# Two-layer conditioned trunk with attention and convolution branches and gated feed-forward

A Trainium2 kernel in Tile, and a series of changes to it. Each change is traced through the code, then its result is given.

For each of two layers the kernel projects normalised tokens, runs grouped-query and neighbourhood attention with a convolution branch beside them, merges the gated branches, and ends with a gated feed-forward block. Most matrix products run on the tensor engine over weights and activations that are split into a high and a low F32R part. PSUM is shared out by tag, with `ps=(3, 2, 2, 1)` slots for "mm", "s", "t" and "o", and most SBUF activations take one of the 31 `unit` slots. Tile's dependency tracking orders the engines, and inside `tc.manual_schedule(engines={PE})` the PE instructions keep the order in which the code writes them. In those stretches `weave` interleaves several matmul groups and calls hooks that issue the norm of a token segment between matmul steps.

## The inputs

The reference program's inputs, by name, type and shape:

~~~text
x: float32 [1, 512, 1024]
c: float32 [1, 1024]
ctx: float32 [1, 256, 1024]
c_ctx: float32 [1024]
w_mod: float32 [2, 1024, 6144]
b_mod: float32 [2, 6144]
norm1_g: float32 [2, 1024]
norm2_g: float32 [2, 1024]
w_in: float32 [2, 1024, 6400]
conv_w: float32 [2, 31, 512]
conv_b: float32 [2, 512]
conv_ln_g: float32 [2, 512]
conv_ln_b: float32 [2, 512]
w_conv_out: float32 [2, 512, 1024]
na_rpb: float32 [2, 8, 15, 31]
w_na_out: float32 [2, 512, 1024]
q_norm_g: float32 [2, 64]
k_norm_g: float32 [2, 64]
w_gqa_out: float32 [2, 512, 1024]
w_out: float32 [2, 1024, 1024]
w_ffn_in: float32 [2, 1024, 5632]
w_ffn_out: float32 [2, 2816, 1024]
final_g: float32 [1024]
~~~

## The kernel

This version passes the check below. Parts that the changes do not touch are left out, as marked.

~~~python
from contextlib import ExitStack
import concourse.bass as bass
import concourse.tile as tile
from concourse import mybir
from concourse._compat import with_exitstack
from concourse.masks import make_identity
F32 = mybir.dt.float32
F32R = mybir.dt.float32r
AF = mybir.ActivationFunctionType
ALU = mybir.AluOpType
AX = mybir.AxisListType
PSUM = bass.MemoryType.PSUM
DRAM = bass.MemoryType.DRAM
PE = mybir.EngineType.PE
SP = mybir.EngineType.SP
P = 128
DEPTH = 2
D = 1024
KT = D // P
SEQ = 512
CTX = 256
TOK = SEQ + CTX
EPS = 1e-6
NEG = -1e30
NPRE = 3
SKEW = 3
NHID = 22
HID_CHUNKS = ((0, 8), (8, 7), (15, 7))
TAPS = 31
PAD = 15
TUNE = dict(nu=31, hid=14, ahead=0, ps=(3, 2, 2, 1), rb=2, seq="g0 v0 k0 b5 g1 q0 v1 b5 g2 s0 v2 s1 b5 g3 s2 v3 q1 b15 s3", ub=6, mp=False, bgp=1.2, gp=(4, 4, 4, 4), wb=3, hk=((2, 5), (5, 11), (3, 6), (6, 12), (2, 5)), pl=1, ev=(2, 1))
V_N1, V_N2, V_CB, V_LG, V_LB, V_CW, V_BM = 0, 8, 16, 20, 24, 28, 152
V_LAYER = 200
V_FINAL = DEPTH * V_LAYER
NVEC = V_FINAL + 8
def f32(ap):
    return ap.bitcast(F32)
@with_exitstack
def trunk(es: ExitStack, tc: tile.TileContext, xin, cvec, vecs, gq, rope, wmod_s, wmod_r, w_in, w_gqa,
          rpb, w_br, w_out, w_fi, w_fo, out):
    nc = tc.nc
    act, dve, pool, pe, dma = nc.scalar, nc.vector, nc.gpsimd, nc.tensor, nc.sync
    cp = es.enter_context(tc.tile_pool(name="const", bufs=1))
    mp = es.enter_context(tc.tile_pool(name="main", bufs=1))
    dp = es.enter_context(tc.tile_pool(name="spill", bufs=1, space=DRAM))
    pp = es.enter_context(tc.tile_pool(name="psum", bufs=1, space=PSUM))
    NU = TUNE["nu"]
    def unit(name, dt=F32):
        return mp.tile([P, TOK], dt, tag="u", bufs=NU, name=name)
    def wide(name, dt=F32):
        return mp.tile([P, 816], dt, tag="U", bufs=6, name=name)
    def small(name, n):
        return mp.tile([P, n], F32, tag="sm%d" % n, bufs=8, name=name)
    PS_BUFS = dict(zip(("mm", "s", "t", "o"), TUNE["ps"]))
    def psum(tag, name):
        return pp.tile([P, 512], F32, tag=tag, bufs=PS_BUFS[tag], name=name)
    turn = [0]
    def psum_any(name):
        turn[0] += 1
        return psum(("mm", "s", "mm", "s", "s")[turn[0] % 5], name)
    ident = cp.tile([P, P], F32, name="ident")
    make_identity(nc, ident)
    ones = cp.tile([P, P], F32, name="ones")
    dve.memset(ones, 1.0)
    mhalf = cp.tile([P, 24], F32, name="mhalf")
    dve.memset(mhalf, -0.5)
    cT = cp.tile([P, KT, 2], F32, name="cT")
    dma.dma_start(cT, cvec)
    vec = cp.tile([P, NVEC], F32, name="vec")
    dma.dma_start(vec, vecs)
    cs = cp.tile([P, KT, 2], F32, name="cs")
    cth = cp.tile([P, KT, 2], F32, name="cth")
# ... lines 73 to 75 left out
    cs4 = cp.tile([P, KT, 4], F32R, name="cs4")
    dve.tensor_copy(cs4[:, :, 0:2], cs)
    dve.tensor_sub(cs4[:, :, 2:4], cs, f32(cs4[:, :, 0:2]))
    cs0 = cp.tile([P, KT, 4], F32, name="cs0")
    dve.memset(cs0, 0.0)
    dve.tensor_copy(cs0[:, :, 0:2], cs)
    sel = cp.tile([4, 2], F32, name="sel")
    dve.tensor_add(sel, ident[0:4, 0:2], ident[0:4, 2:4])
    mods = [cp.tile([P, 48, 2], F32, name="mods%d" % l) for l in range(DEPTH)]
    scl1 = [cp.tile([P, KT, 2], F32, name="scl1_%d" % l) for l in range(DEPTH)]
    scl2 = [cp.tile([P, KT, 2], F32, name="scl2_%d" % l) for l in range(DEPTH)]
    hlb = cp.tile([P, DEPTH * 4], F32, name="hlb")
# ... lines 88 to 90 left out
    xd = dp.tile([KT, P, TOK], F32, name="xd")
    gd = [dp.tile([24, P, TOK], F32, name="gd%d" % l) for l in range(DEPTH)]
    od = [dp.tile([8, P, TOK], F32, name="od%d" % l) for l in range(DEPTH)]
    def lv(l, off, n=1):
        b = l * V_LAYER + off
        return vec[:, b:b + n]
    last_lo = [None]
    def load_w(src, n):
        raw = mp.tile([P, 1024], F32, tag="wraw", bufs=TUNE["rb"], name="wraw")
        dma.dma_start(raw[:, :n], src)
        hi = mp.tile([P, 1024], F32R, tag="whi", bufs=TUNE["wb"], name="whi")
        lo = mp.tile([P, 1024], F32R, tag="wlo", bufs=TUNE["wb"], name="wlo")
        act.copy(hi[:, :n], raw[:, :n])
        last_lo[0] = dve.tensor_sub(lo[:, :n], raw[:, :n], f32(hi[:, :n])).ins
        return hi, lo
    def load_wk(src, k):
        hi, lo = load_w(src, k * P)
        return (hi[:, :k * P].rearrange("p (k f) -> p k f", k=k),
                lo[:, :k * P].rearrange("p (k f) -> p k f", k=k))
    def group_steps(ps, wk, ah, al, c0, c1):
        n = len(ah)
        i = 0
        for k in range(n):
# ... lines 114 to 116 left out
            yield 3 * (c1 - c0)
    def drain(steps):
        for _ in steps:
            pass
    def group(*args):
        drain(group_steps(*args))
    def mods_start(sp, blk):
        st = {}
        def load(kk):
            raw = sp.tile([P, 1024], F32, tag="sraw", bufs=6, name="sraw")
            dma.dma_start(raw, wmod_s[blk, kk])
            st[kk] = [(cs0, raw)]
            if kk % 2 == 1:
                hi = sp.tile([P, 1024], F32R, tag="shi", bufs=3, name="shi")
                lo = sp.tile([P, 1024], F32R, tag="slo", bufs=3, name="slo")
                act.copy(hi, raw)
                dve.tensor_sub(lo, raw, f32(hi))
                st[kk] = [(cs4, hi), (cs4, lo)]
        def mul(kk):
            if kk == 0:
                st["ps"] = psum("mm", "mps")
            for i in range(2):
                k = kk * 2 + i
                for j, (c, w) in enumerate(st[kk]):
                    pe.matmul(st["ps"][0:4, :], c[:, k, :], w[:, i * 512:i * 512 + 512],
                              start=k + j == 0, stop=k == KT - 1 and j == 1)
        def fin():
            row = sp.tile([4, 512], F32, tag="srow", bufs=2, name="srow")
            act.copy(row, st["ps"][0:4, :])
            po = psum("t", "mpo")
            for i in range(4):
                pe.matmul(po[:, 2 * i:2 * i + 2], row[:, i * P:i * P + P], sel, start=True, stop=True)
            f0 = blk * 4
            dve.tensor_tensor(mods[0][:, f0:f0 + 4, :], po[:, 0:8].rearrange("p (i v) -> p i v", v=2),
                              lv(0, V_BM + f0, 4).unsqueeze(2).broadcast_to([P, 4, 2]), ALU.add)
            if blk >= 2:
                f = f0 - 8
                for v in range(2):
                    dve.scalar_tensor_tensor(scl1[0][:, f:f + 4, v], mods[0][:, 8 + f:12 + f, v], 1.0,
                                             lv(0, V_N1 + f, 4), ALU.add, ALU.mult)
        return load, mul, fin
    def mods_rest(rp, l, blk, nv=2, on_pool=False):
        st = {}
        def piece(k):
            raw = rp.tile([P, 512], F32, tag="mraw", bufs=2, name="mraw")
            dma.dma_start(raw, wmod_r[l, blk, k])
            if k == 0:
                st["a"] = mp.tile([P, 2, 512], F32, tag="macc", bufs=1, name="macc")
            a = st["a"]
            for v in range(nv):
                c = cs[:, k, v:v + 1]
                if on_pool:
                    if k == 0:
                        pool.tensor_scalar(a[:, v, :], raw, c, 1.0, ALU.mult, ALU.mult)
                    else:
                        t = rp.tile([P, 512], F32, tag="mtmp", bufs=1, name="mtmp")
                        pool.tensor_scalar(t, raw, c, 1.0, ALU.mult, ALU.mult)
                        pool.tensor_add(a[:, v, :], a[:, v, :], t)
                elif k == 0:
                    dve.tensor_scalar(a[:, v, :], raw, c, None, ALU.mult)
                else:
                    dve.scalar_tensor_tensor(a[:, v, :], raw, c, a[:, v, :], ALU.mult, ALU.add)
        def fin():
            ps = psum("t", "mps")
            a = st["a"]
            for i in range(4):
                for v in range(nv):
                    c = i * 2 + v
                    pe.matmul(ps[:, c:c + 1], a[:, v, i * P:(i + 1) * P], ones[:, 0:1], start=True, stop=True)
            f0 = blk * 4
            dve.tensor_tensor(mods[l][:, f0:f0 + 4, 0:nv],
                              ps[:, 0:8].rearrange("p (i v) -> p i v", v=2)[:, :, 0:nv],
                              lv(l, V_BM + f0, 4).unsqueeze(2).broadcast_to([P, 4, nv]), ALU.add)
        return [lambda k=k: piece(k) for k in range(KT)] + [None, None, fin]
    def make_scale(dst, l, goff, m0, nv=2):
        for v in range(nv):
            dve.scalar_tensor_tensor(dst[:, :, v], mods[l][:, m0:m0 + 8, v], 1.0, lv(l, goff, 8),
                                     ALU.add, ALU.mult)
    def col_power(acc, offs, scale, name):
        n = len(offs)
        ps = psum("t", "ss")
        for j, o in enumerate(offs):
            pe.matmul(ps[:, j:j + 1], acc[:, o:o + P], ones[:, 0:1], start=True, stop=True)
        return power(ps, n, scale, name)
    def power(ps, n, scale, name):
        v = small(name + "v", 24)
        dve.tensor_scalar(v[:, :n], ps[:, :n], scale, EPS, ALU.mult, ALU.add)
        r = small(name + "r", 24)
        pool.tensor_tensor(r[:, :n], v[:, :n], mhalf[:, :n], ALU.pow)
        return r
    def bcast_diag(r, n):
        dg = unit("dg")
        dve.tensor_tensor(dg[:, :n * P].rearrange("p (n t) -> p n t", t=P),
                          ident.unsqueeze(1).broadcast_to([P, n, P]),
                          r[:, :n].unsqueeze(2).broadcast_to([P, n, P]), ALU.mult)
        return dg
# ... lines 213 to 220 left out
    def bcast_cols(r, n, tag, name):
        return bcast_mm(bcast_diag(r, n), n, tag, name)
    def square_acc(xt, acc, f, c0, c1):
        if f == 0:
            act.activation(acc[:, c0:c1], xt[:, c0:c1], AF.Square)
        else:
            sq = unit("sq")
            act.activation(sq[:, c0:c1], xt[:, c0:c1], AF.Square)
            dve.tensor_add(acc[:, c0:c1], acc[:, c0:c1], sq[:, c0:c1])
    def seg_sums(acc, c0, c1):
        return col_power(acc, [c0 + j * P for j in range((c1 - c0) // P)], 1.0 / D, "n")
    def norm_seg(xts, r, seg, l, scl, m0, H):
        c0, c1, v = seg
        ps = bcast_cols(r, (c1 - c0) // P, "s", "nbc")[0][0]
        for k in range(KT):
            yield
            t = unit("nt")
            if len(H[0]) <= k:
                H[0].append(unit("hh", F32R))
                H[1].append(unit("hl", F32R))
            h, lo = H[0][k], H[1][k]
            dve.scalar_tensor_tensor(t[:, c0:c1], xts[k][:, c0:c1], scl[:, k, v:v + 1], ps[:, :c1 - c0],
                                     ALU.mult, ALU.mult)
            sh = mods[l][:, m0 + k, v:v + 1]
            if k % 4 < TUNE["pl"]:
                act.activation(h[:, c0:c1], t[:, c0:c1], AF.Identity, bias=sh)
                dve.scalar_tensor_tensor(lo[:, c0:c1], t[:, c0:c1], sh, f32(h[:, c0:c1]), ALU.add, ALU.subtract)
            else:
                act.activation(t[:, c0:c1], t[:, c0:c1], AF.Identity, bias=sh)
                act.copy(h[:, c0:c1], t[:, c0:c1])
                pool.tensor_sub(lo[:, c0:c1], t[:, c0:c1], f32(h[:, c0:c1]))
    active = []
    def pump(n):
        while n > 0 and active:
            if next(active[0], 0) == 0:
                active.pop(0)
            n -= 1
    def pump_all():
        while active:
            pump(1)
    def weave(gens, hooks, every=1):
        live, n = list(gens), 0
        while live:
            live = [g for g in live if next(g, None) is not None]
            if n in hooks:
                hooks[n]()
            elif n % every == 0:
                pump(1)
            n += 1
        return {a - n: h for a, h in hooks.items() if a >= n}
    def begin(steps):
        active.append(steps)
        pump(1)
    def skewed_out(segs, T, load, mul, done, norms):
        s0, s1 = segs
        whole = [s1, s0] if s0[2] != s1[2] else [(0, T, 0)]
        n0 = KT - SKEW
        wks = {}
        for f in range(n0):
            wk = load(f)
            for q in whole:
                drain(mul(f, wk, q))
                done(f, q)
        for f in range(n0, KT):
            wks[f] = load(f)
            drain(mul(f, wks[f], s0))
            done(f, s0)
        at = TUNE["hk"][0 if s1[1] - s1[0] == SEQ else 1]
        hooks = {a: h for a, h in zip(at, norms[0])}
        for f in range(n0, KT):
            hooks = weave([mul(f, wks[f], s1)], hooks, TUNE["ev"][0 if s1[1] - s1[0] == SEQ else 1])
            done(f, s1)
        pump_all()
    def ranges(T):
        return [(c0, min(c0 + 512, T)) for c0 in range(0, T, 512)]
    BOTH = [(0, SEQ, 0), (SEQ, TOK, 1)]
    w2_first = []
    with (tc.tile_pool(name="start", bufs=1) as sp,
# ... lines 299 to 301 left out
        xts = []
        blks = [mods_start(sp, blk) for blk in (0, 2, 1, 3)]
        def load_x(f):
            xt = unit("x0")
            dma.dma_start(xt, xin[f])
            square_acc(xt, acc, f, 0, TOK)
            xts.append(xt)
# ... lines 309 to 319 left out
        H = [], []
        def xr_part(k, eng):
            xr[k] = unit("xr")
            eng.tensor_mul(xr[k], xts[k], rb)
# ... lines 324 to 336 left out
        kv0 = [psum(q, "gq") for q in ("mm", "s", "s", "mm", "mm", "o")]
        def kv_part(k0):
            for k in range(k0, k0 + 4):
                wh, wl = w2_first[k // 4]
# ... lines 341 to 365 left out
    for l in range(DEPTH):
        last = l == DEPTH - 1
        TQ = SEQ if last else TOK
        NTQ = TQ // P
        segs = [(0, 256, 0), (256, SEQ, 0)] if last else [(SEQ, TOK, 1), (0, SEQ, 0)]
        bg = []
        def bg_step(n, after=None):
            with tc.issue_after(after or last_lo[0]):
                while n > 0 and bg:
                    b = bg.pop(0)
                    if b is None:
                        return
                    b()
                    n -= 1
        def bg_all():
            while bg:
                bg_step(len(bg))
        hh, hl = H
        mrg = {}
        def load_branch(sl):
            yield 0
            h, lo, o = unit("aoh", F32R), unit("aol", F32R), unit("aor")
            dma.dma_start(o[:, :TQ], od[l][sl - 4, :, :TQ])
            act.copy(h[:, :TQ], o[:, :TQ])
            dve.tensor_sub(lo[:, :TQ], o[:, :TQ], f32(h[:, :TQ]))
            mrg["o", sl] = (h, lo)
        def branch(f, b):
            fp, fi = f // 2, f % 2
            if fi == 0 or ("w", fp, b) not in mrg:
                mrg["w", fp, b] = load_wk(w_br[l, b, fp], 8)
            w = mrg["w", fp, b]
            if b == 0:
                mrg["y", f] = unit("ys")
            y = mrg["y", f]
            tg = unit("tg")
            dma.dma_start(tg[:, :TQ], gd[l][b * 8 + f, :, :TQ])
            wk = (w[0][:, fi * 4:fi * 4 + 4, :], w[1][:, fi * 4:fi * 4 + 4, :])
            src = [mrg["o", b * 4 + k] for k in range(4)]
            for c0, c1 in ranges(TQ):
                ps = psum_any("br")
                yield from group_steps(ps, wk, [q[0] for q in src], [q[1] for q in src], c0, c1)
                if b == 0:
                    dve.scalar_tensor_tensor(y[:, c0:c1], tg[:, c0:c1], 1.0, ps[:, :c1 - c0], ALU.add, ALU.mult)
                else:
                    dve.scalar_tensor_tensor(tg[:, c0:c1], tg[:, c0:c1], 1.0, ps[:, :c1 - c0], ALU.add, ALU.mult)
                    pool.tensor_add(y[:, c0:c1], y[:, c0:c1], tg[:, c0:c1])
        with tc.tile_pool(name="att%d" % l, bufs=1) as ap:
            FIRST = ("mm", "s", "s", "mm", "s")
            def load_gqa(ch):
                return [load_w(w_gqa[l, ch, i], 1024) for i in range(2)]
            def gqa_steps(ps, w2, t):
                i = 0
                for k in range(KT):
                    wh, wl = w2[k // 4]
                    o = (k % 4) * 256
                    for a, w in ((hh, wh), (hh, wl), (hl, wh)):
                        pe.matmul(ps[:, :256], a[k][:, t * P:(t + 1) * P], w[:, o:o + 256],
                                  start=i == 0, stop=i == 3 * KT - 1)
                        i += 1
                    yield 3 * 256
            if l:
                w2 = load_gqa(2)
                kv0 = [psum(q, "gq") for q in ("mm", "mm", "mm", "s", "o", "t")]
                hooks = weave([gqa_steps(kv0[t], w2, t) for t in (4, 5)], {a: h for a, h in zip(TUNE["hk"][4], norms[1])})
                for a in sorted(hooks):
                    hooks[a]()
                pump_all()
                weave([gqa_steps(kv0[t], w2, t) for t in range(4)], {})
                manual.__exit__(None, None, None)
            gt = ap.tile([P, 4, 64], F32, tag="gt", bufs=1, name="gt")
# ... lines 436 to 440 left out
            for i, sc in ((0, 0.125), (2, 1.0)):
                tb = unit("rtab")
                tv = tb.rearrange("p (t z d) -> p t z d", t=6, z=2)
                for z in range(2):
                    g = gt[:, i + z, :].unsqueeze(1).broadcast_to([P, 6, 64])
                    dve.scalar_tensor_tensor(tv[:, :, z, :], rr[:, :, z, :], sc, g, ALU.mult, ALU.mult)
                tabs.append(tv)
            def rope_norm(raw, tok0, ntok, nh, tab):
                n = ntok * nh
                sq = unit("rsq")
                act.activation(sq[:, :n * 64], raw[:, :n * 64], AF.Square)
                ss = small("rss", 24)
                dve.tensor_reduce(ss[:, :n], sq[:, :n * 64].rearrange("p (n d) -> p n d", d=64), AX.X, ALU.add)
                dve.tensor_scalar(ss[:, :n], ss[:, :n], 1.0 / 64, EPS, ALU.mult, ALU.add)
                r = small("rr", 24)
                pool.tensor_tensor(r[:, :n], ss[:, :n], mhalf[:, :n], ALU.pow)
                rv = raw.rearrange("p (n d) -> p n d", d=64)
                dve.tensor_tensor(rv, rv, r[:, :n].unsqueeze(2).broadcast_to([P, n, 64]), ALU.mult)
                r4 = raw.rearrange("p (t h d) -> p t h d", t=ntok, h=nh)
                tb = unit("rtb")
                t4 = tb[:, :n * 64].rearrange("p (t h d) -> p t h d", t=ntok, h=nh)
                nlat = 0
                for t in range(ntok):
# ... lines 464 to 469 left out
                    for s in range(2):
                        dve.tensor_tensor(
                            y5[:, :, :, s, :], x5[:, :, :, 1 - s, :],
                            s5[:, :, s, :].unsqueeze(1).broadcast_to([P, nh, 2, 16]), ALU.mult)
                for t in range(ntok):
                    cc = tab[:, tok0 + t, 0, :].unsqueeze(1).broadcast_to([P, nh, 64])
                    dve.tensor_tensor(r4[:, t], r4[:, t], cc, ALU.mult)
                if nlat:
                    w = nlat * nh * 64
                    dve.tensor_add(raw[:, :w], raw[:, :w], tb[:, :w])
            def split2(ps, hi, lo, c0, c1, scale=None):
                n = c1 - c0
                if scale is None:
                    act.copy(hi[:, c0:c1], ps[:, :n])
                    dve.tensor_sub(lo[:, c0:c1], ps[:, :n], f32(hi[:, c0:c1]))
                else:
                    act.activation(hi[:, c0:c1], ps[:, :n], AF.Copy, scale=scale)
                    dve.scalar_tensor_tensor(lo[:, c0:c1], ps[:, :n], scale, f32(hi[:, c0:c1]),
                                             ALU.mult, ALU.subtract)
            def stack_q(hi, lo, T):
                res = []
# ... lines 491 to 527 left out
            def turn_k():
                gk.extend(stack_k(*transpose_pair(lambda t: kraw[:, t * P:(t + 1) * P], TOK, "s")))
            gq_st = {}
            plan = []
            def next_w():
                while len(plan) > 0 and len(ready) < 2:
                    ready.append(plan.pop(0)())
                return ready.pop(0)
# ... lines 536 to 538 left out
                def tok(t):
                    if t == 0:
                        gq_st["w"] = load_gqa(ch) if ch == 0 else next_w()
                        gq_st["raw"] = [unit("qraw") for _ in range(2)]
                    ps = psum(FIRST[t % 5] if ch == 0 else "mm", "gq")
                    yield from gqa_steps(ps, gq_st["w"], t)
                    act.copy(gq_st["raw"][t // 3][:, (t % 3) * 256:(t % 3) * 256 + 256], ps[:, :256])
                def fin():
                    raw = gq_st["raw"]
                    if NTQ == 4:
                        rope_norm(raw[0], 0, 3, 4, tabs[0])
                        rope_norm_q1(raw[1])
                    else:
                        for i in range(2):
                            rope_norm(raw[i], 3 * i, 3, 4, tabs[0])
                def turn_pair(pr):
                    yield 0
                    raw = gq_st["raw"]
                    hi, lo = transpose_pair(
                        lambda t: raw[t // 3][:, (t % 3) * 256 + pr * P:(t % 3) * 256 + pr * P + P], TQ,
                        "s" if ch == 0 else "mm")
                    gq_st[ch * 2 + pr] = stack_q(hi, lo, TQ)
                def rope_norm_q1(raw1):
                    rope_norm(raw1[:, 0:256], 3, 1, 4, tabs[0])
                def tok_fin(t):
                    yield from tok(t)
                    if t == NTQ - 1:
                        fin()
# ... lines 567 to 571 left out
            UW = TQ + 2 * PAD + (0 if last else PAD)
            YW = UW - 2 * PAD
            utiles, ytiles = [], []
            def utile(name):
                return wide(name)[:, :UW]
# ... lines 577 to 623 left out
            def ln_mean():
                s = utile("lns")
                dve.tensor_add(s[:, :YW], ytiles[0][:, :YW], ytiles[1][:, :YW])
                dve.tensor_add(s[:, :YW], s[:, :YW], ytiles[2][:, :YW])
                dve.tensor_add(s[:, :YW], s[:, :YW], ytiles[3][:, :YW])
                ln["s"] = s
# ... lines 630 to 637 left out
            def ln_mean3():
                ln["mean"] = ln_bcast(ln["m"], "lnmb")
# ... lines 640 to 649 left out
            def unit_sq():
                if "sq" not in ln:
                    ln["sq"] = ln["mean2"] = utile("lnsq")
                return ln["sq"]
            def ln_rstd():
                ln["r"] = bcast_diag(col_power(ln["ss"], offs, 1.0 / 512, "ln"), len(offs))
            def ln_rstd2():
                ln["rb"] = ln_bcast(ln["r"], "lnrb")
            def ln_out(j):
                y = ytiles[j]
                b = lv(l, V_LB + j)
                dve.scalar_tensor_tensor(y[:, :YW], y[:, :YW], lv(l, V_LG + j), ln["rb"][:, :YW],
                                         ALU.mult, ALU.mult)
                th = utile("lnth")
                act.activation(th[:, :YW], y[:, :YW], AF.Tanh, bias=hlb[:, l * 4 + j:l * 4 + j + 1], scale=0.5)
                dve.tensor_scalar(y[:, :YW], y[:, :YW], b, 0.5, ALU.add, ALU.mult)
                dve.scalar_tensor_tensor(y[:, :YW], th[:, :YW], 1.0, y[:, :YW], ALU.add, ALU.mult)
                h = wide("ch", F32R)
                lo = unit("cl", F32R)
                src = y[:, 0:SEQ].rearrange("p (r h c) -> p h r c", r=8, h=8)
                def v4(t):
                    return t[:, 0:SEQ].rearrange("p (h r c) -> p h r c", h=8, r=8)
                act.copy(v4(h), src)
                dve.tensor_tensor(v4(lo), src, v4(f32(h)), ALU.subtract)
                if not last:
                    act.copy(h[:, SEQ:TOK], y[:, SEQ + PAD:YW])
                    dve.tensor_sub(lo[:, SEQ:TOK], y[:, SEQ + PAD:YW], f32(h[:, SEQ:TOK]))
                mrg["o", j] = (h, lo)
            for j in range(4):
                bg += [lambda j=j, t=t: conv_taps(j, t) for t in range(TAPS)]
            bg += [ln_mean, None, ln_mean2, None, ln_mean3]
            bg += [lambda j=j: ln_center(j) for j in range(4)] + [None, ln_rstd, None, None, ln_rstd2]
            bg += [lambda j=j: ln_out(j) for j in range(4)]
            if l == 0:
                more = []
                for blk in range(4, 10):
                    more += mods_rest(ap, 0, blk, on_pool=TUNE["mp"])
                more.append(lambda: make_scale(scl2[0], 0, V_N2, 32))
                nb, nm_ = len(bg), len(more)
                for i in range(nm_ - 1, -1, -1):
                    bg.insert((i + 1) * nb // nm_, more[i])
            na_st = {}
            def na_pair(p):
                st = {}
                def q_part(r):
                    if r[0] == 0:
                        st["w"] = next_w()
                        st["hi"], st["lo"] = unit("nqh", F32R), unit("nql", F32R)
                    ps = psum("mm", "nq")
                    yield from group_steps(ps, st["w"], hh, hl, *r)
                    split2(ps, st["hi"], st["lo"], *r, scale=0.125)
                    if r[1] == TQ:
# ... lines 702 to 711 left out
                def v_part(r):
                    if r[0] == 0:
                        st["w"] = next_w()
                        st["v"] = unit("nvf")
                    ps = psum("mm", "nv")
                    yield from group_steps(ps, st["w"], hh, hl, *r)
                    act.copy(st["v"][:, r[0]:r[1]], ps[:, :r[1] - r[0]])
# ... lines 719 to 731 left out
                vt = [lambda s=s: v_turn(s) for s in ((0, 128, 256), (384, 512, 640), (64, 192, 320))]
                def steps(part, w, T):
                    return [(r, (lambda: load_wk(w_in[l, w], KT)) if r[0] == 0 else None, part) for r in ranges(T)]
                return (steps(k_part, 12 + p, TOK) + steps(q_part, 8 + p, TQ), steps(v_part, 16 + p, TOK), vt)
            def gate(g):
                st = {}
                def part(r):
# ... lines 739 to 742 left out
                    t = ap.tile([P, 512], F32, tag="gtan", bufs=2, name="gtan")
                    act.activation(t[:, :r[1] - r[0]], ps[:, :r[1] - r[0]], AF.Tanh, scale=0.5)
                    dma.dma_start(gd[l][g, :, r[0]:r[1]], t[:, :r[1] - r[0]])
                def first():
                    return load_wk(w_in[l, 20 + g], KT)
                return [(r, first if r[0] == 0 else None, part) for r in ranges(TQ)]
            st_o = {}
            def unit_s(u, qi):
                K = u["k"]
                for qt in (u["qt"][qi],):
                    qc = slice(qt * P, qt * P + P)
                    pt = ap.tile([P, TOK], F32, tag="p", bufs=4, name="pt")
                    sm = small("sm", 4)
                    nm = small("nm", 4)
                    Q = u["q"]
                    def score(o, k0, k1):
                        pe.matmul(o, Q[:, qc], K[0][:, k0:k1], start=True, stop=False)
                        pe.matmul(o, Q[:, qc], K[1][:, k0:k1], start=False, stop=True)
# ... lines 761 to 796 left out
            def unit_t(u, qi):
                nk = u["w"] // P
                if qi == 0:
                    u["pT"] = [ap.tile([P, 1536], F32R, tag="pT", bufs=3, name=n)[:, :2 * nk * P].rearrange(
# ... lines 801 to 812 left out
            def unit_v(u):
# ... lines 814 to 834 left out
                if u["new"]:
                    st_o["o"] = ap.tile([P, TOK], F32, tag="oe", bufs=2, name="oe")
# ... lines 837 to 839 left out
                tmp = ap.tile([P, 512], F32, tag="oh", bufs=1, name="oh")
# ... lines 841 to 861 left out
                def get(u):
                    kv = p // 2
                    u["q"] = gq_st[p][sub]
                    u["k"] = gk[kv]
                    k0 = 4 if u["kind"] == "ctx" else 0
                    u["v"] = lambda k: gv[(k + k0) // 3][:, (k + k0) % 3, kv]
                    u["h"] = kv
                return get
            bias_st = {}
            def na_get(p, sub):
                def get(u):
# ... lines 873 to 881 left out
                    if u["jp"] == 0:
                        bias_st["b"] = ap.tile([P, 3, 256], F32, tag="bias", bufs=2, name="bias")
# ... lines 884 to 888 left out
            fills = []
            def add(steps, label=None):
                for q in steps:
                    if isinstance(q, tuple):
                        r, w, part = q
                        if w is not None:
                            plan.append(w)
                        q = lambda r=r, part=part: part(r)
                    fills.append(q)
                if label is not None:
                    need[label] = len(fills)
# ... lines 900 to 920 left out
            for p in range(4):
                qk, vp, vt = na_pair(p)
                b = a + TUNE["gp"][p] * ng // 48
                gs = gates[a:b]
                a = b
                add(qk, "na%d" % p)
                add(vp)
                for i in range(3):
                    add(gs[i:i + 1])
                    add(vt[i:i + 1])
                need["nv%d" % p] = len(fills)
                add(gs[3:])
            add(gates[a:])
            att_fills = len(fills)
            for sl in (8, 9, 10, 11):
                add([lambda sl=sl: load_branch(sl)])
            for b in (0, 2):
                for f in range(NPRE):
                    add([lambda f=f, b=b: branch(f, b)])
            done, cur, spent, bg0 = [0], [None], [0], [0]
            cols = 3 * KT * (24 * TQ + NTQ * 256 + 4 * (TQ + 2 * TOK)) + 4 * 9 * P
            nu = len(units)
            def advance():
                if cur[0] is None:
                    if done[0] == len(fills):
                        return None
                    cur[0] = fills[done[0]]()
# ... lines 948 to 955 left out
            def fill_to(n):
                while done[0] < n:
                    advance()
            def pull(cols):
                while spent[0] < cols:
                    if advance() is None:
                        return
            AHEAD = TUNE["ahead"]
# ... lines 964 to 971 left out
            with tc.manual_schedule(engines={PE}):
# ... lines 973 to 987 left out
                for i, u in enumerate(units):
# ... lines 989 to 995 left out
                    pull(a + 3 * b // 4)
                    if u["slot"] < 8 and u["kind"] == "na":
                        fill_to(need["nv%d" % (u["slot"] - 4)])
                    unit_v(u)
                    pull(a + b)
                    start(i + 2, 1)
                    if i == nu - 4:
                        fill_to(att_fills)
                        bg_all()
                fill_to(len(fills))
        with tc.tile_pool(name="mrg%d" % l, bufs=1) as gp:
            for sl in (4, 5, 6):
                drain(load_branch(sl))
            yh, yl = [], []
            for f in range(KT):
                for b in ((1,) if f < NPRE else (0, 2, 1)):
                    drain(branch(f, b))
                y = mrg["y", f]
                h = gp.tile([P, TOK], F32R, tag="yhl", bufs=16, name="yh")
                lo = gp.tile([P, TOK], F32R, tag="yhl", bufs=16, name="yl")
                act.activation(h[:, :TQ], y[:, :TQ], AF.Copy, scale=0.5)
                dve.scalar_tensor_tensor(lo[:, :TQ], y[:, :TQ], 0.5, f32(h[:, :TQ]), ALU.mult, ALU.subtract)
                yh.append(h)
                yl.append(lo)
            xts = [unit("xn") for _ in range(KT)]
            acc = unit("acc")
            H = [], []
            NL, XT, AC = l, xts, acc
            def load_o(f):
                return load_wk(w_out[l, f], KT)
            def mul_o(f, wk, seg):
                c0, c1, _ = seg
                xo = mrg["xo", f, c0] = gp.tile([P, SEQ], F32, tag="xo", bufs=2, name="xo")
                dma.dma_start(xo[:, :c1 - c0], xin[f, :, c0:c1] if l == 0 else xd[f, :, c0:c1])
                ps = mrg["po", f, c0] = psum_any("wo")
                yield from group_steps(ps, wk, yh, yl, c0, c1)
            def done_o(f, seg):
                c0, c1, v = seg
                dve.scalar_tensor_tensor(XT[f][:, c0:c1], mrg["po", f, c0][:, :c1 - c0], mods[l][:, 16 + f, v:v + 1],
                                         mrg["xo", f, c0][:, :c1 - c0], ALU.mult, ALU.add)
                square_acc(XT[f], AC, f, c0, c1)
            def norms_of(segs, scl, m0, nl):
                res = []
                for q in segs:
                    st = {}
                    res.append((lambda q=q, st=st: st.update(r=seg_sums(AC, q[0], q[1])),
                                lambda q=q, st=st: begin(norm_seg(XT, st["r"], q, nl, scl, m0, H))))
                return res
            manual = tc.manual_schedule(engines={PE})
            manual.__enter__()
            norms = norms_of(segs, scl2[l], 24, l)
            skewed_out(segs, TQ, load_o, mul_o, done_o, norms)
        hh, hl = H
        with tc.tile_pool(name="ffn%d" % l, bufs=1) as fp_:
            if not last:
                for blk in (10, 11):
                    bg += mods_rest(fp_, 0, blk)
                for blk in range(10):
                    bg += mods_rest(fp_, 1, blk, 2 if blk < 4 else 1)
                    if blk == 3:
                        bg.append(lambda: make_scale(scl1[1], 1, V_N1, 8))
                    if blk == 9:
                        bg.append(lambda: make_scale(scl2[1], 1, V_N2, 32, 1))
            else:
# ... lines 1060 to 1063 left out
            def hidden(i):
                if i not in hid:
                    hid[i] = dict(sg=fp_.tile([P, TOK], F32, tag="sg", bufs=2, name="sg"),
                                  h=fp_.tile([P, TOK], F32R, tag="hid", bufs=TUNE["hid"], name="hidh"),
                                  lo=wide("hidl", F32R) if i % 2 else
                                  fp_.tile([P, TOK], F32R, tag="hid", bufs=TUNE["hid"], name="hidl"))
                return hid[i]
            def gate_f(i, c0, c1, tag=None):
                d = hidden(i)
                if "wg" not in d:
                    d["wg"] = load_wk(w_fi[l, i, 0], KT)
                ps = psum(tag, "fg") if tag else psum_any("fg")
                yield from group_steps(ps, d["wg"], hh, hl, c0, c1)
                act.activation(d["sg"][:, c0:c1], ps[:, :c1 - c0], AF.Silu)
            def up_f(i, c0, c1, tag=None):
                d = hidden(i)
                if "wu" not in d:
                    d["wu"] = load_wk(w_fi[l, i, 1], KT)
                ps = psum(tag, "fu") if tag else psum_any("fu")
                yield from group_steps(ps, d["wu"], hh, hl, c0, c1)
                sg, h, lo = d["sg"], d["h"], d["lo"]
                dve.tensor_mul(sg[:, c0:c1], ps[:, :c1 - c0], sg[:, c0:c1])
                act.copy(h[:, c0:c1], sg[:, c0:c1])
                d["done"] = dve.tensor_sub(lo[:, c0:c1], sg[:, c0:c1], f32(h[:, c0:c1])).ins
            def load_f(f):
                wk = load_wk(w_fo[l, f, :, k0:k0 + nk, :], nk)
                bg_step(-(-len(bg) // max(1, slots[0])))
                slots[0] -= 1
                return wk
            def mul_f(f, wk, seg):
                c0, c1, _ = seg
                ps = mrg["pf", f, c0] = psum_any("fo")
                yield from group_steps(ps, wk, gh, gl, c0, c1)
            def done_f(f, seg):
                c0, c1, v = seg
                dve.scalar_tensor_tensor(XT[f][:, c0:c1], mrg["pf", f, c0][:, :c1 - c0], mods[l][:, 40 + f, v:v + 1],
                                         XT[f][:, c0:c1], ALU.mult, ALU.add)
                if lastc:
                    square_acc(XT[f], AC, f, c0, c1)
                    if not last and v == 0:
                        dma.dma_start(xd[f, :, c0:c1], XT[f][:, c0:c1])
            for ci, (k0, nk) in enumerate(HID_CHUNKS):
                lastc = ci == len(HID_CHUNKS) - 1
                if ci == 0:
                    (c0, c1, _), (d0, d1, _) = segs
                    hooks = {a: h for a, h in zip(TUNE["hk"][3 if last else 2], norms[1])}
                    hooks = weave([gate_f(0, c0, c1, "o"), up_f(0, c0, c1, "s")], hooks)
                    weave([gate_f(1, c0, c1, "t")], hooks)
                    pump_all()
                    weave([gate_f(0, d0, d1, "mm"), up_f(0, d0, d1, "mm"), gate_f(1, d0, d1, "mm")], {})
                    manual.__exit__(None, None, None)
                    for c0, c1 in ranges(TQ):
                        drain(up_f(1, c0, c1))
                for i in range(k0, k0 + nk):
                    if i >= 2:
                        for c0, c1 in ranges(TQ):
                            drain(gate_f(i, c0, c1))
                        for c0, c1 in ranges(TQ):
                            drain(up_f(i, c0, c1))
                    if i >= 1:
                        bg_step(-(-3 * len(bg) // max(1, slots[0])), hid[i]["done"])
                    slots[0] -= 3
                gh = [hid[i]["h"] for i in range(k0, k0 + nk)]
                gl = [hid[i]["lo"] for i in range(k0, k0 + nk)]
                if not lastc:
                    for f in range(KT):
                        wk = load_f(f)
                        for v, (c0, c1) in enumerate(ranges(TQ)):
                            drain(mul_f(f, wk, (c0, c1, v)))
                            done_f(f, (c0, c1, v))
                    continue
                AC = unit("acc")
                bg_all()
                H = [], []
                manual = tc.manual_schedule(engines={PE})
                manual.__enter__()
                if not last:
                    norms = norms_of(segs, scl1[1], 0, 1)
                else:
                    def final(q, st):
                        c0, c1, _ = q
                        ps = bcast_cols(st["r"], (c1 - c0) // P, "s", "fbc")[0][0]
                        for k in range(KT):
                            yield
                            o = unit("of")
                            dve.scalar_tensor_tensor(o[:, :c1 - c0], XT[k][:, c0:c1],
                                                     vec[:, V_FINAL + k:V_FINAL + k + 1], ps[:, :c1 - c0],
                                                     ALU.mult, ALU.mult)
                            dma.dma_start(out[k, :, c0:c1], o[:, :c1 - c0])
                    norms = []
                    for q in segs:
                        st = {}
                        norms.append((lambda q=q, st=st: st.update(r=seg_sums(AC, q[0], q[1])),
                                      lambda q=q, st=st: begin(final(q, st))))
                skewed_out(segs, TQ, load_f, mul_f, done_f, norms)
                if last:
                    norms[1][0]()
                    norms[1][1]()
                    pump_all()
                    manual.__exit__(None, None, None)
def layout(i):
    import numpy as np
    L = DEPTH
    a = {k: np.asarray(v) for k, v in i.items()}
    perm = np.arange(SEQ).reshape(8, 8, 8).transpose(1, 0, 2).reshape(-1)
    def c(t):
        return np.ascontiguousarray(t)
    def fm(t):
        return t.T.reshape(KT, P, -1)
# ... lines 1173 to 1175 left out
    def cols(t, n):
        return t.reshape(n, P).T
# ... lines 1178 to 1203 left out
    def ftiles(w):
        n = w.shape[2] // P
        return w.reshape(L, KT, P, n, P).transpose(0, 3, 2, 1, 4).reshape(L, n, P, KT * P)
# ... lines 1207 to 1231 left out
def kernel(**inputs):
# ... lines 1233 to 1237 left out
    args = {k: nc.dram_tensor(k, v.shape, mybir.dt.from_np(v.dtype), kind="ExternalInput").ap()
            for k, v in arrays.items()}
    args["out"] = nc.dram_tensor("out", (KT, P, SEQ), F32, kind="ExternalOutput").ap()
# ... lines 1241 to 1248 left out
~~~

## The check

Each version is built for the chip and then run in the instruction-level simulator with its race detector on. The run must end, and the outputs must be finite and agree with the reference within bounds. A version can fail by a data race (a PSUM bank conflict among them), a semaphore race, a deadlock, NaN or inf, wrong values, a read of memory that it has not written, or a refusal by the build. The simulator fills memory that was never written with NaN and refuses most reads of bytes that still belong to an earlier tile. Tile gives a tile its slot at its first write; tiles of one tag take their slots in the order in which the code first writes them, while other ready work may be reordered; a deadlock over slots is found when the kernel is built.

## Change 1, to the kernel above

~~~diff
--- before.py
+++ after.py
@@ -28,7 +28,7 @@
 HID_CHUNKS = ((0, 8), (8, 7), (15, 7))
 TAPS = 31
 PAD = 15
-TUNE = dict(nu=31, hid=14, ahead=0, ps=(3, 2, 2, 1), rb=2, seq="g0 v0 k0 b5 g1 q0 v1 b5 g2 s0 v2 s1 b5 g3 s2 v3 q1 b15 s3", ub=6, mp=False, bgp=1.2, gp=(4, 4, 4, 4), wb=3, hk=((2, 5), (5, 11), (3, 6), (6, 12), (2, 5)), pl=1, ev=(2, 1))
+TUNE = dict(nu=31, hid=14, ahead=0, ps=(3, 2, 2, 1), rb=2, seq="g0 v0 k0 b5 g1 q0 v1 b5 g2 s0 v2 s1 b5 g3 s2 v3 q1 b15 s3", ub=6, mp=False, bgp=1.2, gp=(4, 4, 4, 4), wb=3, hk=(3, 0, 2, 4, 2, 5))
 V_N1, V_N2, V_CB, V_LG, V_LB, V_CW, V_BM = 0, 8, 16, 20, 24, 28, 152
 V_LAYER = 200
 V_FINAL = DEPTH * V_LAYER
@@ -233,7 +233,6 @@
         c0, c1, v = seg
         ps = bcast_cols(r, (c1 - c0) // P, "s", "nbc")[0][0]
         for k in range(KT):
-            yield
             t = unit("nt")
             if len(H[0]) <= k:
                 H[0].append(unit("hh", F32R))
@@ -242,35 +241,15 @@
             dve.scalar_tensor_tensor(t[:, c0:c1], xts[k][:, c0:c1], scl[:, k, v:v + 1], ps[:, :c1 - c0],
                                      ALU.mult, ALU.mult)
             sh = mods[l][:, m0 + k, v:v + 1]
-            if k % 4 < TUNE["pl"]:
-                act.activation(h[:, c0:c1], t[:, c0:c1], AF.Identity, bias=sh)
-                dve.scalar_tensor_tensor(lo[:, c0:c1], t[:, c0:c1], sh, f32(h[:, c0:c1]), ALU.add, ALU.subtract)
-            else:
-                act.activation(t[:, c0:c1], t[:, c0:c1], AF.Identity, bias=sh)
-                act.copy(h[:, c0:c1], t[:, c0:c1])
-                pool.tensor_sub(lo[:, c0:c1], t[:, c0:c1], f32(h[:, c0:c1]))
-    active = []
-    def pump(n):
-        while n > 0 and active:
-            if next(active[0], 0) == 0:
-                active.pop(0)
-            n -= 1
-    def pump_all():
-        while active:
-            pump(1)
-    def weave(gens, hooks, every=1):
+            act.activation(h[:, c0:c1], t[:, c0:c1], AF.Identity, bias=sh)
+            dve.scalar_tensor_tensor(lo[:, c0:c1], t[:, c0:c1], sh, f32(h[:, c0:c1]), ALU.add, ALU.subtract)
+    def weave(gens, hooks):
         live, n = list(gens), 0
         while live:
             live = [g for g in live if next(g, None) is not None]
             if n in hooks:
                 hooks[n]()
-            elif n % every == 0:
-                pump(1)
             n += 1
-        return {a - n: h for a, h in hooks.items() if a >= n}
-    def begin(steps):
-        active.append(steps)
-        pump(1)
     def skewed_out(segs, T, load, mul, done, norms):
         s0, s1 = segs
         whole = [s1, s0] if s0[2] != s1[2] else [(0, T, 0)]
@@ -285,12 +264,14 @@
             wks[f] = load(f)
             drain(mul(f, wks[f], s0))
             done(f, s0)
-        at = TUNE["hk"][0 if s1[1] - s1[0] == SEQ else 1]
-        hooks = {a: h for a, h in zip(at, norms[0])}
         for f in range(n0, KT):
-            hooks = weave([mul(f, wks[f], s1)], hooks, TUNE["ev"][0 if s1[1] - s1[0] == SEQ else 1])
+            hooks = {}
+            if f == n0:
+                hooks = {TUNE["hk"][0]: norms[0][0]}
+            elif f == n0 + 1:
+                hooks = {TUNE["hk"][1]: norms[0][1]}
+            weave([mul(f, wks[f], s1)], hooks)
             done(f, s1)
-        pump_all()
     def ranges(T):
         return [(c0, min(c0 + 512, T)) for c0 in range(0, T, 512)]
     BOTH = [(0, SEQ, 0), (SEQ, TOK, 1)]
@@ -426,10 +407,7 @@
             if l:
                 w2 = load_gqa(2)
                 kv0 = [psum(q, "gq") for q in ("mm", "mm", "mm", "s", "o", "t")]
-                hooks = weave([gqa_steps(kv0[t], w2, t) for t in (4, 5)], {a: h for a, h in zip(TUNE["hk"][4], norms[1])})
-                for a in sorted(hooks):
-                    hooks[a]()
-                pump_all()
+                weave([gqa_steps(kv0[t], w2, t) for t in (4, 5)], {TUNE["hk"][4]: norms[1][0], TUNE["hk"][5]: norms[1][1]})
                 weave([gqa_steps(kv0[t], w2, t) for t in range(4)], {})
                 manual.__exit__(None, None, None)
             gt = ap.tile([P, 4, 64], F32, tag="gt", bufs=1, name="gt")
@@ -1039,7 +1017,7 @@
                 for q in segs:
                     st = {}
                     res.append((lambda q=q, st=st: st.update(r=seg_sums(AC, q[0], q[1])),
-                                lambda q=q, st=st: begin(norm_seg(XT, st["r"], q, nl, scl, m0, H))))
+                                lambda q=q, st=st: norm_seg(XT, st["r"], q, nl, scl, m0, H)))
                 return res
             manual = tc.manual_schedule(engines={PE})
             manual.__enter__()
@@ -1105,12 +1083,10 @@
             for ci, (k0, nk) in enumerate(HID_CHUNKS):
                 lastc = ci == len(HID_CHUNKS) - 1
                 if ci == 0:
-                    (c0, c1, _), (d0, d1, _) = segs
-                    hooks = {a: h for a, h in zip(TUNE["hk"][3 if last else 2], norms[1])}
-                    hooks = weave([gate_f(0, c0, c1, "o"), up_f(0, c0, c1, "s")], hooks)
-                    weave([gate_f(1, c0, c1, "t")], hooks)
-                    pump_all()
-                    weave([gate_f(0, d0, d1, "mm"), up_f(0, d0, d1, "mm"), gate_f(1, d0, d1, "mm")], {})
+                    for (c0, c1, _), tags, hooks in ((segs[0], ("o", "mm", "t"), {TUNE["hk"][2]: norms[1][0],
+                                                                      TUNE["hk"][3]: norms[1][1]}),
+                                                     (segs[1], ("mm",) * 3, {})):
+                        weave([gate_f(0, c0, c1, tags[0]), up_f(0, c0, c1, tags[1]), gate_f(1, c0, c1, tags[2])], hooks)
                     manual.__exit__(None, None, None)
                     for c0, c1 in ranges(TQ):
                         drain(up_f(1, c0, c1))
@@ -1144,7 +1120,6 @@
                         c0, c1, _ = q
                         ps = bcast_cols(st["r"], (c1 - c0) // P, "s", "fbc")[0][0]
                         for k in range(KT):
-                            yield
                             o = unit("of")
                             dve.scalar_tensor_tensor(o[:, :c1 - c0], XT[k][:, c0:c1],
                                                      vec[:, V_FINAL + k:V_FINAL + k + 1], ps[:, :c1 - c0],
@@ -1154,12 +1129,11 @@
                     for q in segs:
                         st = {}
                         norms.append((lambda q=q, st=st: st.update(r=seg_sums(AC, q[0], q[1])),
-                                      lambda q=q, st=st: begin(final(q, st))))
+                                      lambda q=q, st=st: final(q, st)))
                 skewed_out(segs, TQ, load_f, mul_f, done_f, norms)
                 if last:
                     norms[1][0]()
                     norms[1][1]()
-                    pump_all()
                     manual.__exit__(None, None, None)
 def layout(i):
     import numpy as np
~~~

This change turns `norm_seg` and `final` from generators advanced by `pump` into plain functions that run whole inside a hook, and sets new hook positions and `psum` tags. Two things are to be checked: whether every hook fires before a matmul reads the `H` columns it fills, and whether the `psum` slots taken by `seg_sums` and `bcast_cols` come free without waiting on later PE work.

In `skewed_out`, `n0` is 5 and every `done(f, s0)` precedes the woven loop, so `AC` is complete for `s0`. The hook at 3 falls in the group of `f` = 5, the hook at 0 in that of `f` = 6; groups of 7 or 8 steps reach both positions. `norm_seg` then fills all eight `H` tiles for `s0`, ahead of the next phase's matmuls. The second segment's hooks sit at 2 and 4, or 2 and 5, of 8-step groups that read only the first segment's columns; its own readers are woven afterwards. For `final` in the last layer, `norms[1]` is called outright after `skewed_out`.

`seg_sums` takes "t", which has 2 slots. `gate_f(1, ...)` or `kv0[5]` holds one; the other's earlier holders are read by vector work such as `power`, fed by earlier matmuls. `bcast_cols` takes "s": a `psum_any` group in flight holds at most one of 2, and older ones are drained by `done`. The three "mm" groups over `segs[1]` need the slot of `up_f(0, ...)`, freed by a `tensor_mul` whose matmuls come earlier. None of these slots waits on later PE work.

Verdict: it passes the check.

Result: the version passed the check.

## Change 2, on top of change 1

~~~diff
--- before.py
+++ after.py
@@ -1083,7 +1083,7 @@
             for ci, (k0, nk) in enumerate(HID_CHUNKS):
                 lastc = ci == len(HID_CHUNKS) - 1
                 if ci == 0:
-                    for (c0, c1, _), tags, hooks in ((segs[0], ("o", "mm", "t"), {TUNE["hk"][2]: norms[1][0],
+                    for (c0, c1, _), tags, hooks in ((segs[0], "ott", {TUNE["hk"][2]: norms[1][0],
                                                                       TUNE["hk"][3]: norms[1][1]}),
                                                      (segs[1], ("mm",) * 3, {})):
                         weave([gate_f(0, c0, c1, tags[0]), up_f(0, c0, c1, tags[1]), gate_f(1, c0, c1, tags[2])], hooks)
~~~

This change gives the three woven generators over `segs[0]` the `psum` tags in the string "ott", so that `up_f(0, ...)` takes tag "t" in place of "mm". Two things are to be checked: whether `col_power`, called from the hook, can get a "t" slot at its place in the PE order, and whether indexing the string yields tags that `PS_BUFS` holds.

Over `segs[0]`, `gate_f(0, ...)` now takes "o", and both `up_f(0, ...)` and `gate_f(1, ...)` take "t", which has 2 slots. At `n` = 0 each generator issues its first matmuls, and these first writes claim both "t" slots. After the steps of `n` = 0, 1 and 2, the hook at `TUNE["hk"][2]` = 2 calls `seg_sums`, and `col_power` asks for a third "t" tile.

A "t" slot comes free only after its reader: `dve.tensor_mul` for `up_f`, the Silu activation for `gate_f`. Both stand behind the group's last step, and five of eight steps remain. `manual` is still entered, so PE keeps the written order and the remaining steps stand behind the matmul of `col_power`. That matmul waits for a slot, the slot for its reader, the reader for steps 3 to 7, and those steps for that matmul. The three weight pairs in use also keep all 3 `whi` slots, so later loads stop too.

Indexing "ott" gives "o", "t", "t", all keys of `PS_BUFS`, so the tags themselves are legal. The circle over "t" stands.

Verdict: it deadlocks.

Result: the version deadlocked.

~~~text
DeadlockException: Deadlock detected!
Tile whi_9057 (needed by I-9059, InstTensorCopy from kernel.py::103) is waiting for a slot of tag 'whi' (without tag= or offset=, a tile's tag is its name) of pool 'main' (bufs=3); all of that tag's slots are held by whi_8830, whi_8840, whi_8853.
Tile mraw_9126 (needed by I-9127, InstDMACopy from kernel.py::162) is waiting for a slot of tag 'mraw' (without tag= or offset=, a tile's tag is its name) of pool 'ffn0' (bufs=2); all of that tag's slots are held by mraw_9117, mraw_9122.
Tile wraw_9207 (needed by I-9208, InstDMACopy from kernel.py::100) is waiting for a slot of tag 'wraw' (without tag= or offset=, a tile's tag is its name) of pool 'main' (bufs=2); all of that tag's slots are held by wraw_9055, wraw_9149.
[cut]
~~~

## Change 3, to the kernel above

This one passes the check and is taken as given; later changes start from it.

~~~diff
--- before.py
+++ after.py
@@ -23,12 +23,13 @@
 EPS = 1e-6
 NEG = -1e30
 NPRE = 3
+NB = 4
 SKEW = 3
 NHID = 22
 HID_CHUNKS = ((0, 8), (8, 7), (15, 7))
 TAPS = 31
 PAD = 15
-TUNE = dict(nu=31, hid=14, ahead=0, ps=(3, 2, 2, 1), rb=2, seq="g0 v0 k0 b5 g1 q0 v1 b5 g2 s0 v2 s1 b5 g3 s2 v3 q1 b15 s3", ub=6, mp=False, bgp=1.2, gp=(4, 4, 4, 4), wb=3, hk=((2, 5), (5, 11), (3, 6), (6, 12), (2, 5)), pl=1, ev=(2, 1))
+TUNE = dict(nu=31, hid=14, ahead=0, ps=(3, 2, 2, 1), rb=2, seq="g0 v0 k0 b5 g1 q0 v1 b5 g2 s0 v2 s1 b5 g3 s2 v3 q1 b15 s3", ub=6, bgp=1.2, gp=(4, 4, 4, 4), wb=3, hk=((2, 5), (5, 11), (3, 6), (6, 12), (2, 5)), pl=1, ev=(2, 1), ma=7, gs=14, lb=1)
 V_N1, V_N2, V_CB, V_LG, V_LB, V_CW, V_BM = 0, 8, 16, 20, 24, 28, 152
 V_LAYER = 200
 V_FINAL = DEPTH * V_LAYER
@@ -155,38 +156,42 @@
                     dve.scalar_tensor_tensor(scl1[0][:, f:f + 4, v], mods[0][:, 8 + f:12 + f, v], 1.0,
                                              lv(0, V_N1 + f, 4), ALU.add, ALU.mult)
         return load, mul, fin
-    def mods_rest(rp, l, blk, nv=2, on_pool=False):
+    def mods_rest(rp, l, blk, nv=2, turned=True, tag="mraw"):
         st = {}
         def piece(k):
-            raw = rp.tile([P, 512], F32, tag="mraw", bufs=2, name="mraw")
+            raw = rp.tile([P, 512], F32, tag=tag, bufs=2, name="mraw")
             dma.dma_start(raw, wmod_r[l, blk, k])
             if k == 0:
                 st["a"] = mp.tile([P, 2, 512], F32, tag="macc", bufs=1, name="macc")
             a = st["a"]
             for v in range(nv):
                 c = cs[:, k, v:v + 1]
-                if on_pool:
-                    if k == 0:
-                        pool.tensor_scalar(a[:, v, :], raw, c, 1.0, ALU.mult, ALU.mult)
-                    else:
-                        t = rp.tile([P, 512], F32, tag="mtmp", bufs=1, name="mtmp")
-                        pool.tensor_scalar(t, raw, c, 1.0, ALU.mult, ALU.mult)
-                        pool.tensor_add(a[:, v, :], a[:, v, :], t)
-                elif k == 0:
+                if k == 0:
                     dve.tensor_scalar(a[:, v, :], raw, c, None, ALU.mult)
                 else:
                     dve.scalar_tensor_tensor(a[:, v, :], raw, c, a[:, v, :], ALU.mult, ALU.add)
         def fin():
+            a = st["a"]
+            f0 = blk * 4
             ps = psum("t", "mps")
-            a = st["a"]
             for i in range(4):
                 for v in range(nv):
                     c = i * 2 + v
                     pe.matmul(ps[:, c:c + 1], a[:, v, i * P:(i + 1) * P], ones[:, 0:1], start=True, stop=True)
-            f0 = blk * 4
             dve.tensor_tensor(mods[l][:, f0:f0 + 4, 0:nv],
                               ps[:, 0:8].rearrange("p (i v) -> p i v", v=2)[:, :, 0:nv],
                               lv(l, V_BM + f0, 4).unsqueeze(2).broadcast_to([P, 4, nv]), ALU.add)
+        def fin_turn(v):
+            f0 = blk * 4
+            ps = psum("t", "mps")
+            for i in range(4):
+                pe.transpose(ps[:, i * P:(i + 1) * P], st["a"][:, v, i * P:(i + 1) * P], ident)
+            s = small("ms", 4)
+            dve.tensor_reduce(s, ps.rearrange("p (i c) -> p i c", c=P), AX.X, ALU.add)
+            dve.tensor_add(mods[l][:, f0:f0 + 4, v], s, lv(l, V_BM + f0, 4))
+        if turned:
+            return ([lambda k=k: piece(k) for k in range(KT)] +
+                    [None, None] + [lambda v=v: fin_turn(v) for v in range(nv)])
         return [lambda k=k: piece(k) for k in range(KT)] + [None, None, fin]
     def make_scale(dst, l, goff, m0, nv=2):
         for v in range(nv):
@@ -455,7 +460,6 @@
                 r = small("rr", 24)
                 pool.tensor_tensor(r[:, :n], ss[:, :n], mhalf[:, :n], ALU.pow)
                 rv = raw.rearrange("p (n d) -> p n d", d=64)
-                dve.tensor_tensor(rv, rv, r[:, :n].unsqueeze(2).broadcast_to([P, n, 64]), ALU.mult)
                 r4 = raw.rearrange("p (t h d) -> p t h d", t=ntok, h=nh)
                 tb = unit("rtb")
                 t4 = tb[:, :n * 64].rearrange("p (t h d) -> p t h d", t=ntok, h=nh)
@@ -477,6 +481,7 @@
                 if nlat:
                     w = nlat * nh * 64
                     dve.tensor_add(raw[:, :w], raw[:, :w], tb[:, :w])
+                dve.tensor_tensor(rv, rv, r[:, :n].unsqueeze(2).broadcast_to([P, n, 64]), ALU.mult)
             def split2(ps, hi, lo, c0, c1, scale=None):
                 n = c1 - c0
                 if scale is None:
@@ -682,9 +687,8 @@
             bg += [lambda j=j: ln_out(j) for j in range(4)]
             if l == 0:
                 more = []
-                for blk in range(4, 10):
-                    more += mods_rest(ap, 0, blk, on_pool=TUNE["mp"])
-                more.append(lambda: make_scale(scl2[0], 0, V_N2, 32))
+                for blk in range(4, TUNE["ma"]):
+                    more += mods_rest(ap, 0, blk, turned=False)
                 nb, nm_ = len(bg), len(more)
                 for i in range(nm_ - 1, -1, -1):
                     bg.insert((i + 1) * nb // nm_, more[i])
@@ -934,6 +938,8 @@
             att_fills = len(fills)
             for sl in (8, 9, 10, 11):
                 add([lambda sl=sl: load_branch(sl)])
+            for sl in range(4, 4 + TUNE["lb"]):
+                add([lambda sl=sl: load_branch(sl)])
             for b in (0, 2):
                 for f in range(NPRE):
                     add([lambda f=f, b=b: branch(f, b)])
@@ -1004,12 +1010,22 @@
                         bg_all()
                 fill_to(len(fills))
         with tc.tile_pool(name="mrg%d" % l, bufs=1) as gp:
-            for sl in (4, 5, 6):
+            for sl in range(4 + TUNE["lb"], 7):
                 drain(load_branch(sl))
             yh, yl = [], []
+            if l == 0:
+                for blk in range(TUNE["ma"], 10):
+                    bg += mods_rest(gp, 0, blk, tag="xo")
+                bg.append(lambda: make_scale(scl2[0], 0, V_N2, 32))
+            slots_g = [TUNE["gs"]]
+            for f in range(NPRE, NB):
+                for b in (0, 2):
+                    drain(branch(f, b))
             for f in range(KT):
-                for b in ((1,) if f < NPRE else (0, 2, 1)):
+                for b in ((1,) if f < NB else (0, 2, 1)):
                     drain(branch(f, b))
+                    bg_step(-(-len(bg) // max(1, slots_g[0])))
+                    slots_g[0] -= 1
                 y = mrg["y", f]
                 h = gp.tile([P, TOK], F32R, tag="yhl", bufs=16, name="yh")
                 lo = gp.tile([P, TOK], F32R, tag="yhl", bufs=16, name="yl")
@@ -1017,6 +1033,7 @@
                 dve.scalar_tensor_tensor(lo[:, :TQ], y[:, :TQ], 0.5, f32(h[:, :TQ]), ALU.mult, ALU.subtract)
                 yh.append(h)
                 yl.append(lo)
+            bg_all()
             xts = [unit("xn") for _ in range(KT)]
             acc = unit("acc")
             H = [], []
~~~

## Change 4, on top of change 3

~~~diff
--- before.py
+++ after.py
@@ -178,20 +178,10 @@
                 for v in range(nv):
                     c = i * 2 + v
                     pe.matmul(ps[:, c:c + 1], a[:, v, i * P:(i + 1) * P], ones[:, 0:1], start=True, stop=True)
+            f0 = blk * 4
             dve.tensor_tensor(mods[l][:, f0:f0 + 4, 0:nv],
                               ps[:, 0:8].rearrange("p (i v) -> p i v", v=2)[:, :, 0:nv],
                               lv(l, V_BM + f0, 4).unsqueeze(2).broadcast_to([P, 4, nv]), ALU.add)
-        def fin_turn(v):
-            f0 = blk * 4
-            ps = psum("t", "mps")
-            for i in range(4):
-                pe.transpose(ps[:, i * P:(i + 1) * P], st["a"][:, v, i * P:(i + 1) * P], ident)
-            s = small("ms", 4)
-            dve.tensor_reduce(s, ps.rearrange("p (i c) -> p i c", c=P), AX.X, ALU.add)
-            dve.tensor_add(mods[l][:, f0:f0 + 4, v], s, lv(l, V_BM + f0, 4))
-        if turned:
-            return ([lambda k=k: piece(k) for k in range(KT)] +
-                    [None, None] + [lambda v=v: fin_turn(v) for v in range(nv)])
         return [lambda k=k: piece(k) for k in range(KT)] + [None, None, fin]
     def make_scale(dst, l, goff, m0, nv=2):
         for v in range(nv):
~~~

This change deletes `fin_turn` and the `turned` branch from `mods_rest`, so every caller receives the list ending in `fin`, which sums `st["a"]` by matmuls against `ones`. Two things are to be checked: whether `fin` reads only `ps` columns that its matmuls wrote when `nv` is 1, and whether every caller's list still fills its `mods` columns before `make_scale` reads them.

With `nv` = 1, `piece` fills only `a[:, 0, :]`. `fin` then runs four matmuls into columns `c = i * 2 + v`, which are 0, 2, 4 and 6, from `a[:, 0, ...]`. The read `[:, :, 0:nv]` of the eight columns viewed as pairs selects exactly those four; with `nv` = 2 all eight are written and read. Each column is one complete `start=True, stop=True` matmul. The Trainium skill's page "PSUM — Partial Sum Buffer" states that the opening flag clears status bits and not data, so earlier columns survive. The product with `ones[:, 0:1]` sums over partitions, the sum that `fin_turn` took after its transposes. The second `f0 = blk * 4` repeats the value.

Every list is now eight pieces, two `None` entries and one `fin`. `bg_step` pops from the front, and each `make_scale` is appended behind its blocks. `scl2[0]` reads columns 32 to 39, blocks 8 and 9. `scl1[1]` reads 8 to 15, blocks 2 and 3 with both `v`. `scl2[1]` reads only `v` = 0 of blocks 8 and 9, which `nv` = 1 fills. Each read finds written columns.

Verdict: it passes the check.

Result: the version passed the check.
